# A change to a kernel

A Trainium2 kernel in Tile. Each change is traced through the code before it is run; then its result is given, and at the end why.

## The inputs

From the reference program:

~~~python
D_MODEL = 1024
BATCH = 1
SEQ = 256
DEPTH = 2
GRID_W = 64
CTX_LEN = 256
HEAD_DIM = 128
N_HEADS = D_MODEL // HEAD_DIM
N_KV_HEADS = N_HEADS // 4
Q_GROUP = N_HEADS // N_KV_HEADS
Q_BLOCK = 128
ATTN_SCALE = HEAD_DIM ** -0.5
ROPE_THETA = 10000.0
ROPE_PAIRS = HEAD_DIM // 4
CONV_WIDTH = 31
CONV_CH = D_MODEL
POOL_WINDOWS = (2, 4, 8, 16)
POOL_GROUPS = len(POOL_WINDOWS)
POOL_CH = D_MODEL
POOL_GROUP_CH = POOL_CH // POOL_GROUPS
N_BRANCH = 3
D_FF = 2816
FFN_CONV_WIDTH = 3
N_MOD = 6
ATTN_W = N_HEADS * HEAD_DIM
KV_W = N_KV_HEADS * HEAD_DIM
Q_END = ATTN_W
K_END = Q_END + KV_W
V_END = K_END + KV_W
CONV_END = V_END + 2 * CONV_CH
POOL_END = CONV_END + POOL_CH
D_IN = POOL_END + N_BRANCH * D_MODEL
DEEPNORM_ALPHA = (2 * DEPTH) ** 0.25
DEEPNORM_BETA = (8 * DEPTH) ** -0.25
LN_EPS = 1e-5
RMS_EPS = 1e-6
kernel_name = "hybrid_gated_parallel_diffusion_trunk"
_drawn_inputs = setup_inputs
def setup_inputs(seed: int = 0) -> dict:
    key = jax.random.key(seed)
    ks = iter(jax.random.split(key, 32))
    def nrm(shape, scale):
        return jax.random.normal(next(ks), shape, jnp.float32) * scale
    L = DEPTH
    D = D_MODEL
    return {
        'x': nrm((BATCH, SEQ, D), 1.0),
        'c': nrm((BATCH, D), 1.0),
        'ctx': nrm((BATCH, CTX_LEN, D), 1.0),
        'c_ctx': nrm((D,), 1.0),
        'w_ada': nrm((L, D, N_MOD * D), 0.5 * D ** -0.5),
        'b_ada': nrm((L, N_MOD * D), 0.02),
        'w_in': nrm((L, D, D_IN), D ** -0.5),
        'b_in': nrm((L, D_IN), 0.02),
        'q_gain': 1.0 + nrm((L, HEAD_DIM), 0.02),
        'k_gain': 1.0 + nrm((L, HEAD_DIM), 0.02),
        'conv_dw_w': nrm((L, CONV_WIDTH, CONV_CH), CONV_WIDTH ** -0.5),
        'conv_dw_b': nrm((L, CONV_CH), 0.02),
        'conv_ln_g': 1.0 + nrm((L, CONV_CH), 0.02),
        'conv_ln_b': nrm((L, CONV_CH), 0.02),
        'conv_pw_w': nrm((L, CONV_CH, D), CONV_CH ** -0.5),
        'conv_pw_b': nrm((L, D), 0.02),
        'pool_w': nrm((L, POOL_GROUPS, POOL_GROUP_CH, POOL_GROUP_CH), POOL_GROUP_CH ** -0.5),
        'pool_scale': 1.0 + nrm((L, POOL_CH), 0.1),
        'w_out': nrm((L, D, D), DEEPNORM_BETA * D ** -0.5),
        'b_out': nrm((L, D), 0.02),
        'ln1_g': 1.0 + nrm((L, D), 0.02),
        'ln1_b': nrm((L, D), 0.02),
        'ln2_g': 1.0 + nrm((L, D), 0.02),
        'ln2_b': nrm((L, D), 0.02),
        'w_up': nrm((L, D, 2 * D_FF), D ** -0.5),
        'ffn_dw_w': nrm((L, FFN_CONV_WIDTH, D_FF), FFN_CONV_WIDTH ** -0.5),
        'ffn_dw_b': nrm((L, D_FF), 0.02),
        'w_down': nrm((L, D_FF, D), DEEPNORM_BETA * D_FF ** -0.5),
    }
def setup_inputs(seed=0):
    import zlib
    import numpy as np
    out = dict(_drawn_inputs(seed))
    spreads = {}
    factors = {'ctx': 8.0,
     'c_ctx': 4.779,
     'b_ada': 5.272,
     'b_in': 8.0,
     'q_gain': 8.0,
     'k_gain': 8.0,
     'conv_dw_b': 8.0,
     'conv_ln_g': 53.038,
     'conv_ln_b': 49.801,
     'conv_pw_b': 37.945,
     'pool_scale': 7.399,
     'b_out': 22.359,
     'ffn_dw_b': 22.582}
    for name, (base, spread) in spreads.items():
        noise = np.random.default_rng([zlib.crc32(name.encode()), seed]).standard_normal(out[name].shape)
        drawn = base * np.exp(spread * noise) if base else spread * noise
        out[name] = jnp.asarray(drawn.astype(out[name].dtype))
    for name, factor in factors.items():
        out[name] = (out[name] * factor).astype(out[name].dtype)
    return out
~~~

## The kernel

This version passes the check below.

~~~python
from contextlib import ExitStack
import concourse.bass as bass
import concourse.tile as tile
from concourse import mybir
from concourse._compat import with_exitstack
F32 = mybir.dt.float32
F32R = mybir.dt.float32r
AF = mybir.ActivationFunctionType
ALU = mybir.AluOpType
AX = mybir.AxisListType
P = 128
DEPTH = 2
D = 1024
KT = 8
SEQ = 256
NTOK = 512
NH = 8
HD = 128
DFF = 2816
FT = 22
KTAPS = 31
Q_END, K_END, V_END = 1024, 1280, 1536
CONV_END, POOL_END = 3584, 4608
ALPHA = float((2 * DEPTH) ** 0.25)
LN_EPS = 1e-5
RMS_EPS = 1e-6
WINDOWS = (2, 4, 8, 16)
CH = 1024
NW = 4
NRAW = 8
LA = 8
LS = 2
NSLOT = 54
NFF = 3
QLATE = 1
FLUSH = (12, 12)
LATER = 1
HEAD_AT = (0, 1, 3, 4, 6, 7, 9, 10)
MIX_AT = 4
GRP = 2
NADA = ((0, 0), (0, 0))
TAPS_LATER = 60
NTAPS = ((12, 6, 12, 1000), (10, 6, 10, 1000))
_VEC = [
    ("b_in", 60), ("b_ada", 48), ("dw_b", 8), ("cln_g", 8), ("cln_b", 8), ("pw_b", 8),
    ("pscale", 8), ("b_out", 8), ("ln1_g", 8), ("ln1_b", 8), ("ln2_g", 8), ("ln2_b", 8),
    ("fdw_b", 22), ("fdw_w", 66), ("dw_w", 248),
]
VOFF = {}
_o = 0
for _n, _w in _VEC:
    VOFF[_n] = _o
    _o += _w
NV = _o
_ADA = {
    (0, "mix"): ((0, 2), (0, 4), (0, 3)), (0, "up"): ((0, 5), (1, 1), (1, 0)),
    (1, "mix"): ((1, 2), (1, 4), (1, 3)), (1, "up"): ((1, 5),),
}
def _spread(main, extra):
    res, n = [], 0
    for i, x in enumerate(main):
        res.append(x)
        while n < len(extra) and n * len(main) < (i + 1) * len(extra):
            res.append(extra[n])
            n += 1
    return res
def weight_order(l):
    o = [("conv", l, j, h) for j in range(8) for h in range(2)]
    o += [("k", l, 0), ("k", l, 1), ("v", l, 0), ("v", l, 1)]
    o += [("q", l, i, h) for i in range(4) for h in range(2)]
    for n in range(16):
        b, i = (("g0", "g2", "pool")[n % 3], n // 3) if n < 12 else ("g1", n - 12)
        o += [(b, l, 2 * i), (b, l, 2 * i + 1)]
        if n >= MIX_AT and (n - MIX_AT) % 3 == 0 and n - MIX_AT < 12:
            o.append(("plw", l, (n - MIX_AT) // 3))
    o += [("pw", l, c) for c in range(8)]
    ada = {ph: [("ada", a, m, k) for a, m in _ADA.get((l, ph), ()) for k in range(KT)] for ph in ("mix", "up")}
    n = NADA[l][0]
    o = o[:GRP] + ada["mix"][:n] + _spread(o[GRP:], ada["mix"][n:])
    o += [("wout", l, c) for c in range(8)]
    up = [("up", l, j, h) for j in range(FT) for h in range(2)]
    n = NADA[l][1]
    o += up[:GRP] + ada["up"][:n] + _spread(up[GRP:], ada["up"][n:])
    o += [("down", l, c, p) for c in range(8) for p in range(3)]
    return o
def full_order():
    first = [
        [("ad0", 0, q, 0), ("ad0", 0, q, 1), ("x", 0, 2 * q), ("x", 0, 2 * q + 1), ("ad0", 0, q, 2), ("ad0", 0, q, 3)]
        for q in range(4)
    ]
    o = weight_order(0)
    conv = [x for x in o if x[0] == "conv"][:4]
    res = first[0] + [conv[0]] + first[1][:1] + [conv[1]] + first[1][1:4] + [conv[2]] + first[1][4:5] + [conv[3]] + first[1][5:]
    return res + first[2] + first[3] + [x for x in o if x not in conv] + weight_order(1)
ORDER = full_order()
def width(it):
    if it[0] == "x":
        return 0
    if it[0] == "plw":
        return 512
    if it[0] == "down":
        return (1024, 1024, 768)[it[3]]
    return 1024
OFFSET, _o = {}, 0
for _it in ORDER:
    OFFSET[_it] = _o
    _o += P * width(_it)
NWST = _o
@with_exitstack
def trunk(ctx: ExitStack, tc: tile.TileContext, xT, cT, wst, vec, brow, grow, rope, icnt, ident, out):
    nc = tc.nc
    V, A, G, PE, SP = nc.vector, nc.scalar, nc.gpsimd, nc.tensor, nc.sync
    const = ctx.enter_context(tc.tile_pool(name="const", bufs=1))
    wp = ctx.enter_context(tc.tile_pool(name="wp", bufs=NW))
    sp = ctx.enter_context(tc.tile_pool(name="sp", bufs=1))
    st = ctx.enter_context(tc.tile_pool(name="st", bufs=4))
    pmm = ctx.enter_context(tc.tile_pool(name="pmm", bufs=4, space=bass.MemoryType.PSUM))
    pax = ctx.enter_context(tc.tile_pool(name="pax", bufs=3, space=bass.MemoryType.PSUM))
    pad = ctx.enter_context(tc.tile_pool(name="pad", bufs=1, space=bass.MemoryType.PSUM))
    cnt = [0]
    def uid(name):
        cnt[0] += 1
        return f"{name}{cnt[0]}"
    def S(dt=F32, name="s"):
        return sp.tile([P, 512], dt, tag="s", name=uid(name), bufs=NSLOT)
    def mmb():
        return pmm.tile([P, 512], F32, tag="mm", name=uid("mm"))
    def aux():
        return pax.tile([P, 512], F32, tag="ax", name=uid("ax"))
    def sm(w, name, bufs=None):
        return st.tile([P, w], F32, tag=f"sm_{name}", name=uid(name), bufs=bufs)
    ID = const.tile([P, P], F32, name="ID")
    ct = const.tile([P, KT, 2], F32, name="ct")
    A.dma_start(ct, cT.rearrange("p (k s) -> p k s", s=2))
    A.dma_start(ID, ident)
    vt = [const.tile([P, NV], F32, name=f"vt{l}") for l in range(DEPTH)]
    A.dma_start(vt[0], vec[0])
    ic = const.tile([P, 4, 2, 8], F32, name="ic")
    A.dma_start(ic, icnt.to_broadcast([P, 64]).rearrange("p (g e t) -> p g e t", g=4, e=2))
    mhalf = const.tile([P, 4], F32, name="mhalf")
    V.memset(mhalf, -0.5)
    def col(l, name, j, n=1):
        o = VOFF[name] + j
        return vt[l][:, o:o + n]
    raw, split = {}, {}
    xr = []
    nxt = {"load": 0, "split": 0, "use": 0}
    others = [i for i, it in enumerate(ORDER) if it[0] not in ("ada", "ad0", "x")]
    ahead = [([j for j in others if j > i] + [len(ORDER) - 1] * LS)[LS - 1] for i in range(len(ORDER))]
    def load_to(i):
        while nxt["load"] <= min(i, len(ORDER) - 1):
            it = ORDER[nxt["load"]]
            w, o = width(it), OFFSET[it]
            if it[0] == "x":
                xr.append(S(name="x"))
                SP.dma_start(xr[-1], xT[it[2]])
                nxt["load"] += 1
                continue
            t = wp.tile([P, CH], F32, tag="raw", name=f"raw{nxt['load']}", bufs=NRAW)
            SP.dma_start(t[:, :w], wst[o:o + P * w].rearrange("(p c) -> p c", p=P))
            raw[it] = t
            nxt["load"] += 1
    def split_to(i):
        while nxt["split"] <= min(i, len(ORDER) - 1):
            n = nxt["split"]
            it = ORDER[n]
            nxt["split"] += 1
            load_to(n)
            if it[0] in ("ada", "ad0", "x"):
                continue
            w = width(it)
            hi = wp.tile([P, CH], F32R, tag="hi", name=f"hi{n}")
            lo = wp.tile([P, CH], F32R, tag="lo", name=f"lo{n}")
            r = raw.pop(it)
            A.activation(hi[:, :w], r[:, :w], AF.Copy)
            V.tensor_tensor(lo[:, :w], r[:, :w], hi[:, :w].bitcast(F32), op=ALU.subtract)
            split[it] = (hi, lo)
    def take(it):
        while True:
            i = nxt["use"]
            nxt["use"] += 1
            load_to(i + LA)
            split_to(ahead[i])
            if ORDER[i][0] != "ada" and unfinished:
                unfinished.pop(0)()
            if ORDER[i] == it:
                return raw.pop(it) if it[0] == "ad0" else split.pop(it)
            if ORDER[i][0] == "ada":
                ada(*ORDER[i][1:])
    def take_ada():
        while ORDER[nxt["use"]][0] == "ada":
            i = nxt["use"]
            nxt["use"] += 1
            load_to(i + LA)
            split_to(ahead[i])
            ada(*ORDER[i][1:])
        while unfinished:
            unfinished.pop(0)()
    sc = const.tile([P, KT, 32], F32, name="sc")
    V.memset(sc, 0.0)
    A.activation(sc[:, :, 0:2], ct, AF.Silu)
    mods = {}
    ada_ps = {}
    unfinished = []
    def ada(l, m, k):
        w = raw.pop(("ada", l, m, k))
        if k == 0:
            ada_ps[l, m] = pad.tile([P, 256], F32, tag="ad", name=uid("ad"))
        ps = ada_ps[l, m]
        for j in range(4):
            PE.matmul(
                ps[32 * j:32 * j + 32, :], sc[:, k, :], w[:, j * 256:(j + 1) * 256], start=(k == 0), stop=(k == KT - 1),
            )
        if k == KT - 1:
            del ada_ps[l, m]
            row = sm(256, "adarow", bufs=1)
            V.tensor_copy(row, ps)
            unfinished.append(lambda: ada_end(l, m, row))
    def ada_end(l, m, row):
        pt = aux()
        for b in range(2):
            PE.transpose(pt[:, b * P:(b + 1) * P], row[:, b * P:(b + 1) * P], ID)
        mt = const.tile([P, KT, 2], F32, name=f"mod{l}_{m}")
        V.tensor_tensor(
            mt.rearrange("p (j b) s -> p b j s", b=2),
            pt[:, :256].rearrange("p (b j x) -> p b j x", b=2, j=4)[:, :, :, 0:2],
            col(l, "b_ada", m * 8, 8).rearrange("p (j b) -> p b j", b=2).unsqueeze(3).to_broadcast([P, 2, 4, 2]),
            op=ALU.add,
        )
        mods[l, m] = mt
    def bc2(c):
        return c.unsqueeze(2).to_broadcast([P, KT, 2])
    def mm3(ps, pairs, first=True, last=True):
        n = len(pairs)
        for i, ((lh, ll), (rh, rl)) in enumerate(pairs):
            PE.matmul(ps, lh, rh, start=(first and i == 0), stop=False)
            PE.matmul(ps, lh, rl, start=False, stop=False)
            PE.matmul(ps, ll, rh, start=False, stop=(last and i == n - 1))
    def part(hl, a, b):
        return hl[0][:, a:b], hl[1][:, a:b]
    def lo_of(src, hi, T):
        lo = S(F32R, name="lo")
        V.tensor_tensor(lo[:, :T], src[:, :T], hi[:, :T].bitcast(F32), op=ALU.subtract)
        return lo
    def hilo(src, T):
        hi = S(F32R, name="hi")
        A.activation(hi[:, :T], src[:, :T], AF.Copy)
        return hi, lo_of(src, hi, T)
    def v3(t, ns):
        return t[:, :ns * SEQ].rearrange("p (s t) -> p s t", s=ns)
    def half(s):
        return slice(s * SEQ, (s + 1) * SEQ)
    def mmB(w, src, T, ps=None, s=None):
        ps = mmb() if ps is None else ps
        a, b = (0, T) if s is None else (s * SEQ, (s + 1) * SEQ)
        mm3(ps[:, a:b], [(part(w, k * P, (k + 1) * P), part(src[k], a, b)) for k in range(len(src))])
        return ps
    def mm_by_k(its, src, ks, T, s=None):
        a, b = (0, T) if s is None else (s * SEQ, (s + 1) * SEQ)
        for k in ks:
            for w, ps in its:
                mm3(ps[:, a:b], [(part(w, k * P, (k + 1) * P), part(src[k], a, b))], first=(k == 0), last=(k == KT - 1))
    class Norm:
        def __init__(self):
            self.nat, self.stats = {}, {}
        def feed(self, i, s, pair):
            a = aux()
            for tt in range(2):
                for c2 in range(2):
                    o = s * SEQ + tt * P
                    PE.transpose(a[:, tt * 256 + c2 * P:tt * 256 + (c2 + 1) * P], pair[c2][:, o:o + P], ID)
            n = S(name="nat")
            A.activation(n, a, AF.Copy)
            self.nat[i, s] = n
            for tt in range(2):
                if (s, tt) not in self.stats:
                    self.stats[s, tt] = st.tile([P, 4, 6], F32, tag="bst", name=uid("bst"), bufs=5)
                V.bn_stats(self.stats[s, tt][:, i, :], a[:, tt * 256:(tt + 1) * 256])
        def norm(self, s):
            mv = sm(4, "mv")
            for tt in range(2):
                V.bn_aggr(mv[:, 2 * tt:2 * tt + 2], self.stats[s, tt].rearrange("p a b -> p (a b)"))
            ve, rs = sm(2, "ve"), sm(2, "lrs")
            V.tensor_scalar(ve, mv.rearrange("p (t x) -> p t x", x=2)[:, :, 1], LN_EPS, None, op0=ALU.add)
            G.tensor_tensor(rs, ve, mhalf[:, :2], op=ALU.pow)
            nm = sm(2, "nm")
            V.scalar_tensor_tensor(
                nm, mv.rearrange("p (t x) -> p t x", x=2)[:, :, 0], -1.0, rs, op0=ALU.mult, op1=ALU.mult,
            )
            for i in range(4):
                n = self.nat[i, s]
                for tt in range(2):
                    if i % 2:
                        A.activation(
                            n[:, half(tt)], n[:, half(tt)], AF.Identity, scale=rs[:, tt:tt + 1], bias=nm[:, tt:tt + 1],
                        )
                    else:
                        V.tensor_scalar(
                            n[:, half(tt)], n[:, half(tt)], mv[:, 2 * tt:2 * tt + 1], rs[:, tt:tt + 1],
                            op0=ALU.subtract, op1=ALU.mult,
                        )
        def back(self, i, s):
            a = aux()
            for c2 in range(2):
                for tt in range(2):
                    o = tt * 256 + c2 * P
                    PE.transpose(a[:, c2 * 256 + tt * P:c2 * 256 + (tt + 1) * P], self.nat[i, s][:, o:o + P], ID)
            return a
    class Residual:
        def __init__(self, gmod, xres, ns):
            self.ln, self.gmod, self.xres, self.ns, self.sT = Norm(), gmod, xres, ns, {}
        def feed(self, c, ps, s):
            if c not in self.sT:
                self.sT[c] = S(name="sT")
            V.scalar_tensor_tensor(
                self.sT[c][:, half(s)], ps[:, half(s)], self.gmod[:, c, s:s + 1], self.xres[c][:, half(s)],
                op0=ALU.mult, op1=ALU.add,
            )
            if c % 2:
                self.ln.feed(c // 2, s, (self.sT[c - 1], self.sT[c]))
        def norm(self, s):
            self.ln.norm(s)
        def modulated(self, s, sA, sB, ag, ab, hs, xs, keep=True):
            for i in range(4):
                a = self.ln.back(i, s)
                for c2 in range(2):
                    c = 2 * i + c2
                    if c not in hs:
                        hs[c] = S(F32R, name="hh"), S(F32R, name="hl")
                    hh, hl = hs[c]
                    src = a[:, half(c2)]
                    A.activation(hh[:, half(s)], src, AF.Identity, scale=sA[:, c, s:s + 1], bias=sB[:, c, s:s + 1])
                    t = S(name="h32")
                    V.tensor_scalar(
                        t[:, :SEQ], src, sA[:, c, s:s + 1], sB[:, c, s:s + 1], op0=ALU.mult, op1=ALU.add,
                    )
                    V.tensor_tensor(hl[:, half(s)], t[:, :SEQ], hh[:, half(s)].bitcast(F32), op=ALU.subtract)
                    if keep:
                        if c not in xs:
                            xs[c] = S(name="xr")
                        A.activation(xs[c][:, half(s)], src, AF.Identity, scale=ag[:, c:c + 1], bias=ab[:, c:c + 1])
    def affine(l, name, shift, scale, tag):
        sA = const.tile([P, KT, 2], F32, name=f"sA{tag}")
        sB = const.tile([P, KT, 2], F32, name=f"sB{tag}")
        V.tensor_scalar(sA, scale, 1.0, None, op0=ALU.add)
        V.tensor_tensor(sB, sA, bc2(col(l, name + "_b", 0, 8)), op=ALU.mult)
        V.tensor_tensor(sB, sB, shift, op=ALU.add)
        V.tensor_tensor(sA, sA, bc2(col(l, name + "_g", 0, 8)), op=ALU.mult)
        ag = const.tile([P, KT], F32, name=f"ag{tag}")
        ab = const.tile([P, KT], F32, name=f"ab{tag}")
        V.tensor_scalar(ag, col(l, name + "_g", 0, 8), ALPHA, None, op0=ALU.mult)
        V.tensor_scalar(ab, col(l, name + "_b", 0, 8), ALPHA, None, op0=ALU.mult)
        return sA, sB, ag, ab
    for m in range(2):
        mods[0, m] = const.tile([P, KT, 2], F32, name=f"mod0_{m}")
    one_p = const.tile([P, KT, 2], F32, name="one_p")
    hT = []
    convpre = {}
    ad0_ps = {}
    def ad0(q, kk):
        w = take(("ad0", 0, q, kk))
        if kk == 0:
            ad0_ps[q] = pad.tile([P, 256], F32, tag="ad", name=uid("ad"))
        for k2 in range(2):
            for j in range(4):
                o = k2 * 512 + j * P
                PE.matmul(
                    ad0_ps[q][32 * j:32 * j + 32, :P], sc[:, 2 * kk + k2, :], w[:, o:o + P],
                    start=(kk + k2 == 0), stop=(kk + k2 == 4),
                )
    def ad0_end(q):
        row = sm(256, "adarow", bufs=1)
        V.tensor_copy(row[:, :P], ad0_ps[q][:, :P])
        pt = aux()
        PE.transpose(pt[:, :P], row[:, :P], ID)
        hk = slice(2 * q, 2 * q + 2)
        for m in (1, 0):
            o = 64 * (1 - m)
            V.tensor_tensor(
                mods[0, m][:, hk, :], pt[:, o:o + 64].rearrange("p (j x) -> p j x", j=2)[:, :, 0:2],
                col(0, "b_ada", m * 8 + 2 * q, 2).unsqueeze(2).to_broadcast([P, 2, 2]), op=ALU.add,
            )
        V.tensor_scalar(one_p[:, hk, :], mods[0, 1][:, hk, :], 1.0, None, op0=ALU.add)
        for k in (2 * q, 2 * q + 1):
            hi, h32 = S(F32R, name="hi"), S(name="h32")
            for s in range(2):
                sh, sl = mods[0, 0][:, k, s:s + 1], one_p[:, k, s:s + 1]
                A.activation(hi[:, half(s)], xr[k][:, half(s)], AF.Identity, scale=sl, bias=sh)
                V.tensor_scalar(h32[:, half(s)], xr[k][:, half(s)], sl, sh, op0=ALU.mult, op1=ALU.add)
            hT.append((hi, lo_of(h32, hi, NTOK)))
    for kk in range(4):
        ad0(0, kk)
    ad0_end(0)
    for q in range(4):
        for i in range(4):
            it = ("conv", 0, i // 2, i % 2)
            if q == 0:
                convpre[it] = take(it), mmb()
            mm_by_k([convpre[it]], hT, (2 * q, 2 * q + 1), NTOK)
            if q < 3:
                ad0(q + 1, i)
        if q < 3:
            ad0_end(q + 1)
    xres = None
    later = []
    for l in range(DEPTH):
        last = l == DEPTH - 1
        ns = 1 if last else 2
        T = ns * SEQ
        nt = T // P
        mixctx = ExitStack()
        mp = mixctx.enter_context(tc.tile_pool(name=f"mix{l}", bufs=1))
        bg = []
        def run_bg(phase):
            with tc.high_priority(offset=-TAPS_LATER):
                for _ in range(min(NTAPS[l][phase], len(bg))):
                    bg.pop(0)()
        gl, H = {}, {}
        cln = Norm()
        def taps(j):
            def first():
                H[j] = S(name="H")
                V.tensor_scalar(
                    H[j][:, :T], gl[j][:, :T], col(l, "dw_w", 15 * 8 + j), col(l, "dw_b", j), op0=ALU.mult, op1=ALU.add,
                )
            def tap(k):
                d = k - 15
                a, b = max(0, -d), min(SEQ, SEQ - d)
                h, g = v3(H[j], ns), v3(gl[j], ns)
                V.scalar_tensor_tensor(
                    h[:, :, a:b], g[:, :, a + d:b + d], col(l, "dw_w", k * 8 + j), h[:, :, a:b], op0=ALU.mult, op1=ALU.add,
                )
            fs = [first]
            for k in range(KTAPS):
                if k != 15:
                    fs.append(lambda k=k: tap(k))
            return fs
        def cfeed(j):
            for s in range(ns):
                cln.feed(j // 2, s, (H[j - 1], H[j]))
        if l == 1:
            convpre = {it: (w, mmb()) for it, (w, _) in convpre.items()}
            mm_by_k(convpre.values(), hT, range(KT), T)
        for j in range(8):
            pa, pg = (
                convpre[it][1] if it in convpre else mmB(take(it), hT, T) for it in (("conv", l, j, 0), ("conv", l, j, 1))
            )
            sg = S(name="sg")
            A.activation(sg[:, :T], pg[:, :T], AF.Sigmoid, bias=col(l, "b_in", 12 + 8 + j))
            gl[j] = S(name="gl")
            V.scalar_tensor_tensor(
                gl[j][:, :T], pa[:, :T], col(l, "b_in", 12 + j), sg[:, :T], op0=ALU.add, op1=ALU.mult,
            )
            if j % 2:
                for f0, f1 in zip(taps(j - 1), taps(j)):
                    bg += [f0, f1]
                bg.append(lambda j=j: cfeed(j))
            run_bg(0)
            if j == 3:
                gr = mp.tile([P, 4, P], F32, name="gr")
                A.dma_start(gr, grow[l:l + 1, :].to_broadcast([P, 512]).rearrange("p (a d) -> p a d", a=4))
                rt = S(name="rt").rearrange("p (a t d) -> p a t d", a=2, t=2)
                A.dma_start(rt, rope.rearrange("p (a t d) -> p a t d", a=2, t=2))
                gc = mp.tile([P, 2, 2, 2, P], F32, name="gc")
                for a in range(2):
                    for b in range(2):
                        G.tensor_tensor(
                            gc[:, a, b], rt[:, b], gr[:, 2 * a + b:2 * a + b + 1, :].to_broadcast([P, 2, P]), op=ALU.mult,
                        )
                if l == 0:
                    A.dma_start(vt[1], vec[1])
            if j == LATER:
                while later:
                    later.pop(0)()
        def natural(its, boff, nts):
            bq = mp.tile([P, 256], F32, tag="bq", name=uid("bq"), bufs=2)
            A.dma_start(bq, brow[l:l + 1, boff:boff + 256].to_broadcast([P, 256]))
            ws = [take(it) for it in its]
            res = []
            for tp in range(nts // 2):
                ps = mmb()
                for tt in range(2):
                    t0 = (2 * tp + tt) * P
                    mm3(
                        ps[:, tt * 256:(tt + 1) * 256],
                        [(part(hT[k], t0, t0 + P), part(ws[k // 4], (k % 4) * 256, (k % 4 + 1) * 256)) for k in range(KT)],
                    )
                sb = S(name="nat")
                V.tensor_tensor(
                    sb.rearrange("p (t n) -> p t n", t=2), ps.rearrange("p (t n) -> p t n", t=2),
                    bq.unsqueeze(1).to_broadcast([P, 2, 256]), op=ALU.add,
                )
                res.append(sb)
            return res
        def sumsq(sb):
            sq = S(name="sq")
            ss = sm(4, "ss")
            for i in range(4):
                A.activation(sq[:, i * HD:(i + 1) * HD], sb[:, i * HD:(i + 1) * HD], AF.Square, accum_out=ss[:, i:i + 1])
            return ss
        def rotate(sb, tp, which):
            x4 = sb.rearrange("p (t h d) -> p t h d", t=2, h=2)
            o = S(name="rot")
            o4 = o.rearrange("p (t h d) -> p t h d", t=2, h=2)
            if tp == 0:
                cg = gc[:, which, 0].unsqueeze(2).to_broadcast([P, 2, 2, P])
                sgn = gc[:, which, 1].unsqueeze(2).to_broadcast([P, 2, 2, P])
                b = S(name="rotb")
                b4 = b.rearrange("p (t h d) -> p t h d", t=2, h=2)
                G.tensor_tensor(b4[:, :, :, 0:64], x4[:, :, :, 64:128], sgn[:, :, :, 0:64], op=ALU.mult)
                G.tensor_tensor(b4[:, :, :, 64:128], x4[:, :, :, 0:64], sgn[:, :, :, 64:128], op=ALU.mult)
                V.tensor_tensor(o4, x4, cg, op=ALU.mult)
                V.tensor_tensor(o, o, b, op=ALU.add)
            else:
                g = gr[:, 2 * which:2 * which + 1, :].to_broadcast([P, 4, P])
                V.tensor_tensor(
                    o.rearrange("p (a d) -> p a d", a=4), sb.rearrange("p (a d) -> p a d", a=4), g, op=ALU.mult,
                )
            return o
        kT = []
        knat = natural([("k", l, 0), ("k", l, 1)], 1024, 4)
        krot = []
        for tp in range(2):
            ss = sumsq(knat[tp])
            rs = sm(4, "krs")
            V.tensor_scalar(ss, ss, 1.0 / HD, RMS_EPS, op0=ALU.mult, op1=ALU.add)
            G.tensor_tensor(rs, ss, mhalf, op=ALU.pow)
            kn = S(name="kn")
            for i in range(4):
                A.activation(kn[:, i * HD:(i + 1) * HD], knat[tp][:, i * HD:(i + 1) * HD], AF.Copy, scale=rs[:, i:i + 1])
            krot.append(rotate(kn, tp, 1))
        run_bg(1)
        vnat = natural([("v", l, 0), ("v", l, 1)], 1280, 4)
        for h in range(2):
            pt = aux()
            for t in range(4):
                PE.transpose(
                    pt[:, t * P:(t + 1) * P], krot[t // 2][:, (t % 2) * 256 + h * P:(t % 2) * 256 + (h + 1) * P], ID,
                )
            kt = S(name="kT")
            A.activation(kt, pt, AF.Copy)
            kT.append(kt)
        run_bg(1)
        qT, rq = {}, {}
        def q_transpose(i, qrot):
            for h2 in range(2):
                pt = aux()
                for t in range(nt):
                    PE.transpose(
                        pt[:, t * P:(t + 1) * P], qrot[t // 2][:, (t % 2) * 256 + h2 * P:(t % 2) * 256 + (h2 + 1) * P], ID,
                    )
                qt = S(name="qT")
                A.activation(qt[:, :T], pt[:, :T], AF.Copy)
                qT[2 * i + h2] = qt
        pend = []
        for i in range(4):
            qn = natural([("q", l, i, 0), ("q", l, i, 1)], 256 * i, nt)
            qrot = []
            for tp in range(nt // 2):
                ss = sumsq(qn[tp])
                r = sm(4, "rq", bufs=9)
                V.tensor_scalar(ss, ss, HD * RMS_EPS, None, op0=ALU.add)
                G.tensor_tensor(r, ss, mhalf, op=ALU.pow)
                rq[i, tp] = r
                qrot.append(rotate(qn[tp], tp, 0))
            pend.append((i, qrot))
            if len(pend) > QLATE:
                q_transpose(*pend.pop(0))
            run_bg(1)
        def softmax(p, ps_s, r):
            mx, nb, rs, ri = sm(1, "mx"), sm(1, "nb"), sm(1, "rs"), sm(1, "ri")
            V.tensor_reduce(mx, ps_s, axis=AX.X, op=ALU.max, negate=True)
            V.tensor_tensor(nb, mx, r, op=ALU.mult)
            A.activation(p, ps_s, AF.Exp, scale=r, bias=nb, accum_out=rs)
            V.reciprocal(ri, rs)
            A.activation(p, p, AF.Copy, scale=ri)
        def attn_probs(h):
            kv = h // 4
            hh = h % 2
            res = {}
            for qt in range(2):
                r = rq[h // 2, 0][:, qt * 2 + hh:qt * 2 + hh + 1]
                s_ps = aux()
                PE.matmul(s_ps, qT[h][:, qt * P:(qt + 1) * P], kT[kv], start=True, stop=True)
                p = S(name="p")
                softmax(p, s_ps, r)
                res[qt] = (p, 0, (0, 1, 2, 3))
            if not last:
                s_ps = aux()
                p = S(name="p")
                for q2 in range(2):
                    PE.matmul(
                        s_ps[:, half(q2)], qT[h][:, (2 + q2) * P:(3 + q2) * P], kT[kv][:, 256:512], start=True, stop=True,
                    )
                for q2 in range(2):
                    softmax(p[:, half(q2)], s_ps[:, half(q2)], rq[h // 2, 1][:, q2 * 2 + hh:q2 * 2 + hh + 1])
                    res[2 + q2] = (p, q2 * 256, (2, 3))
            return res
        def attn_turn(ps_):
            pts = {}
            for qt, (p, c0, kts) in ps_.items():
                if c0 == 0:
                    t_ps = aux()
                    for kt in range(4):
                        PE.transpose(t_ps[:, kt * P:(kt + 1) * P], p[:, kt * P:(kt + 1) * P], ID)
                    pt = S(name="pT")
                    A.activation(pt, t_ps, AF.Copy)
                pts[qt] = pt, c0, kts
            return pts
        def attn_out(h, pts):
            kv = h // 4
            o = aux()
            for qt, (pt, c0, kts) in pts.items():
                for n, kt in enumerate(kts):
                    PE.matmul(
                        o[:, qt * P:(qt + 1) * P],
                        vnat[kt // 2][:, (kt % 2) * 256 + kv * P:(kt % 2) * 256 + (kv + 1) * P],
                        pt[:, c0 + n * P:c0 + (n + 1) * P],
                        start=(n == 0), stop=(n == len(kts) - 1),
                    )
            m = S(name="m")
            V.tensor_tensor(m[:, :T], o[:, :T], gate.pop((0, h))[:, :T], op=ALU.mult)
            mt[h] = m
        mt = {}
        gate = {}
        def gates(b, c):
            ps = mmB(take((f"g{b}", l, c)), hT, T)
            g = S(name="g")
            A.activation(g[:, :T], ps[:, :T], AF.Sigmoid, bias=col(l, "b_in", 36 + 8 * b + c))
            gate[b, c] = g
        def madd(c, src):
            V.tensor_tensor(mt[c][:, :T], mt[c][:, :T], src[:, :T], op=ALU.add)
        def pooled(g):
            w = 2 << g
            res = []
            for c2 in range(2):
                ps = mmB(take(("pool", l, 2 * g + c2)), hT, T)
                u = mp.tile([P, 2, 272], F32, tag="pu", name=uid("pu"), bufs=2)
                V.memset(u[:, :ns, 0:8], 0.0)
                V.memset(u[:, :ns, 264:272], 0.0)
                A.activation(u[:, :ns, 8:264], v3(ps, ns), AF.Identity, bias=col(l, "b_in", 28 + 2 * g + c2))
                cur = u
                for lev in range(g + 1):
                    a = 1 << lev
                    nx = mp.tile([P, 2, 272], F32, tag="pl", name=uid("pl"), bufs=3)
                    lo, hi = a, 272 - (a if lev else 0)
                    sh0, sh1 = (-1, 0) if lev == 0 else (-a // 2, a // 2)
                    V.tensor_tensor(
                        nx[:, :ns, lo:hi], cur[:, :ns, lo + sh0:hi + sh0], cur[:, :ns, lo + sh1:hi + sh1], op=ALU.add,
                    )
                    cur = nx
                o = S(name="pooled")
                V.scalar_tensor_tensor(
                    v3(o, ns), cur[:, :ns, 8:264], 1.0 / w, u[:, :ns, 8:264], op0=ALU.mult, op1=ALU.subtract,
                )
                for s in range(ns):
                    oe = o[:, half(s)].rearrange("p (e t) -> p e t", t=8)[:, ::31, :]
                    ce, ue = (x[:, s, 8:264].rearrange("p (e t) -> p e t", t=8)[:, ::31, :] for x in (cur, u))
                    V.tensor_tensor(oe, ce, ic[:, g], op=ALU.mult)
                    V.tensor_tensor(oe, oe, ue, op=ALU.subtract)
                res.append(hilo(o, T))
            return res
        def mixed(g, pl):
            w = take(("plw", l, g))
            for c2 in range(2):
                c = 2 * g + c2
                ps = mmb()
                mm3(
                    ps[:, :T],
                    [(part(w, k * 256 + c2 * P, k * 256 + c2 * P + P), part(pl[k], 0, T)) for k in range(2)],
                )
                t = S(name="mx")
                V.scalar_tensor_tensor(
                    t[:, :T], ps[:, :T], col(l, "pscale", c), gate.pop((2, c))[:, :T], op0=ALU.mult, op1=ALU.mult,
                )
                madd(c, t)
        state, pls = {}, {}
        for n in range(16):
            if pend:
                q_transpose(*pend.pop(0))
            i, b = (n // 3, (0, 2, "pool")[n % 3]) if n < 12 else (n - 12, 1)
            if b == "pool":
                pls[i] = pooled(i)
            else:
                gates(b, 2 * i)
                gates(b, 2 * i + 1)
            for h in range(NH):
                at = HEAD_AT[h]
                if n == at + 2:
                    attn_out(h, state.pop(h))
                elif n == at + 1:
                    state[h] = attn_turn(state[h])
                elif n == at:
                    state[h] = attn_probs(h)
            if n >= MIX_AT and (n - MIX_AT) % 3 == 0 and n - MIX_AT < 12:
                mixed((n - MIX_AT) // 3, pls.pop((n - MIX_AT) // 3))
            run_bg(2 if n < FLUSH[l] else 3)
        for s in range(ns):
            cln.norm(s)
        cT_ = []
        for i in range(4):
            a = [cln.back(i, s) for s in range(ns)]
            for c2 in range(2):
                c = 2 * i + c2
                hi, sf = S(F32R, name="ch"), S(name="cs")
                for t in (hi, sf):
                    for s in range(ns):
                        A.activation(
                            t[:, half(s)], a[s][:, half(c2)], AF.Silu, scale=col(l, "cln_g", c), bias=col(l, "cln_b", c),
                        )
                cT_.append((hi, lo_of(sf, hi, T)))
        mT = []
        if l == 0:
            xres = []
        its = [(take(("pw", l, c)), mmb()) for c in range(GRP)]
        mm_by_k(its, cT_, range(KT), T)
        for c in range(8):
            ps = its[c][1] if c < GRP else mmB(take(("pw", l, c)), cT_, T)
            if l == 0:
                xres.append(S(name="x"))
                A.dma_start(xres[c], xT[c])
            t = S(name="pwo")
            V.scalar_tensor_tensor(
                t[:, :T], ps[:, :T], col(l, "pw_b", c), gate.pop((1, c))[:, :T], op0=ALU.add, op1=ALU.mult,
            )
            madd(c, t)
            mT.append(hilo(mt[c], T))
        mixctx.close()
        for k in range(KT):
            for s in range(ns):
                gb = sm(1, "gb")
                V.tensor_tensor(gb, mods[l, 2][:, k, s:s + 1], col(l, "b_out", k), op=ALU.mult)
                A.activation(
                    xres[k][:, half(s)], xres[k][:, half(s)], AF.Identity, bias=gb, scale=ALPHA if l == 0 else 1.0,
                )
        aff = affine(l, "ln1", mods[l, 3], mods[l, 4], f"m{l}")
        r = Residual(mods[l, 2], xres, ns)
        hs, xs = {}, {}
        for c in range(4 if ns == 2 else 8):
            ps = mmB(take(("wout", l, c)), mT, T)
            for s in range(ns):
                r.feed(c, ps, s)
        up = [(j, h) for j in range(2) for h in range(2)][:GRP]
        if ns == 2:
            ws = [take(("wout", l, c)) for c in range(4, 8)]
            pss = [mmb() for _ in ws]
            for c in range(4):
                mmB(ws[c], mT, T, pss[c], 0)
                r.feed(4 + c, pss[c], 0)
            r.norm(0)
            for c in range(4):
                mmB(ws[c], mT, T, pss[c], 1)
                r.feed(4 + c, pss[c], 1)
            r.modulated(0, *aff, hs, xs)
            ws = [take(("up", l, j, h)) for j, h in up]
            take_ada()
            its = [(w, mmb()) for w in ws]
            hT2 = [hs[k] for k in range(KT)]
            mm_by_k(its, hT2, range(KT), T, 0)
            r.norm(1)
            r.modulated(1, *aff, hs, xs)
            mm_by_k(its, hT2, range(KT), T, 1)
        else:
            ws = [take(("up", l, j, h)) for j, h in up]
            take_ada()
            r.norm(0)
            r.modulated(0, *aff, hs, xs)
            hT2 = [hs[k] for k in range(KT)]
            its = [(w, mmb()) for w in ws]
            mm_by_k(its, hT2, range(KT), T)
        upps = {x: ps for x, (_, ps) in zip(up, its)}
        xres = [xs[k] for k in range(KT)]
        ffctx = ExitStack()
        fp = ffctx.enter_context(tc.tile_pool(name=f"ff{l}", bufs=1))
        act = {}
        for j in range(FT):
            pa = upps.get((j, 0)) or mmB(take(("up", l, j, 0)), hT2, T)
            pu = upps.get((j, 1)) or mmB(take(("up", l, j, 1)), hT2, T)
            acc = fp.tile([P, 512], F32, tag="acc", name=uid("acc"), bufs=3)
            A.activation(
                acc[:, :T], pa[:, :T], AF.Identity, scale=col(l, "fdw_w", FT + j), bias=col(l, "fdw_b", j),
            )
            a3, p3 = v3(acc, ns), v3(pa, ns)
            V.scalar_tensor_tensor(
                a3[:, :, 1:], p3[:, :, :-1], col(l, "fdw_w", j), a3[:, :, 1:], op0=ALU.mult, op1=ALU.add,
            )
            V.scalar_tensor_tensor(
                a3[:, :, :-1], p3[:, :, 1:], col(l, "fdw_w", 2 * FT + j), a3[:, :, :-1], op0=ALU.mult, op1=ALU.add,
            )
            A.activation(acc[:, :T], acc[:, :T], AF.Silu)
            V.tensor_tensor(acc[:, :T], acc[:, :T], pu[:, :T], op=ALU.mult)
            if j < NFF:
                hi = fp.tile([P, 512], F32R, tag="ah", name=uid("ah"), bufs=NFF)
                lo = fp.tile([P, 512], F32R, tag="al", name=uid("al"), bufs=NFF)
            else:
                hi, lo = S(F32R, name="ah"), S(F32R, name="al")
            A.activation(hi[:, :T], acc[:, :T], AF.Copy)
            V.tensor_tensor(lo[:, :T], acc[:, :T], hi[:, :T].bitcast(F32), op=ALU.subtract)
            act[j] = (hi, lo)
        def down(c, ps, ws, s=None):
            a, b = (0, T) if s is None else (s * SEQ, (s + 1) * SEQ)
            mm3(ps[:, a:b], [(part(ws[j // 8], j % 8 * P, (j % 8 + 1) * P), part(act[j], a, b)) for j in range(FT)])
        r = Residual(mods[l, 5], xres, ns)
        for c in range(KT - (ns == 2)):
            ps = mmb()
            down(c, ps, [take(("down", l, c, p)) for p in range(3)])
            for s in range(ns):
                r.feed(c, ps, s)
        if not last:
            aff = affine(l, "ln2", mods[1, 0], mods[1, 1], "n")
            ws = [take(("down", l, 7, p)) for p in range(3)]
            ps = mmb()
            hs, xs = {}, {}
            down(7, ps, ws, 0)
            r.feed(7, ps, 0)
            r.norm(0)
            down(7, ps, ws, 1)
            convpre = {}
            for j in range(GRP):
                it = ("conv", 1, j // 2, j % 2)
                convpre[it] = take(it), None
            take_ada()
            r.feed(7, ps, 1)
            r.modulated(0, *aff, hs, xs)
            hT = [hs[k] for k in range(KT)]
            xres = [xs[k] for k in range(KT)]
            later.append(lambda r=r: r.norm(1))
            later.append(lambda r=r, aff=aff, hs=hs: r.modulated(1, *aff, hs, {}, keep=False))
        else:
            r.norm(0)
            for i in range(4):
                a = r.ln.back(i, 0)
                for c2 in range(2):
                    c = 2 * i + c2
                    o = S(name="o")
                    A.activation(
                        o[:, :T], a[:, half(c2)], AF.Identity, scale=col(l, "ln2_g", c), bias=col(l, "ln2_b", c),
                    )
                    SP.dma_start(out[c * P:(c + 1) * P, :], o[:, :T])
        ffctx.close()
def _tiles(w):
    import numpy as np
    k, n = w.shape
    return np.ascontiguousarray(w.reshape(k // P, P, n).transpose(1, 0, 2)).reshape(P, -1)
def _lay_out(inp):
    import numpy as np
    a = {k: np.asarray(v) for k, v in inp.items()}
    perm = np.arange(HD).reshape(2, 2, 32).transpose(1, 0, 2).reshape(-1)
    swap = np.concatenate([perm[64:], perm[:64]])
    hperm = np.concatenate([h * HD + perm for h in range(10)])
    x = np.concatenate([a["x"][0], a["ctx"][0]], axis=0)
    xT = np.ascontiguousarray(x.T.reshape(KT, P, NTOK))
    c2 = np.stack([a["c"][0], a["c_ctx"]], axis=1)
    cT = np.ascontiguousarray(c2.reshape(KT, P, 2).transpose(1, 0, 2)).reshape(P, 2 * KT)
    wst = []
    for it in ORDER:
        kind, l = it[:2]
        if kind == "x":
            continue
        if kind == "ad0":
            w = a["w_ada"][l][256 * it[3]:256 * (it[3] + 1)]
            w = np.concatenate([w[:, D * m + 256 * it[2]:D * m + 256 * (it[2] + 1)] for m in (1, 0)], axis=1)
        elif kind == "ada":
            w = a["w_ada"][l][P * it[3]:P * (it[3] + 1), D * it[2]:D * (it[2] + 1)]
        elif kind == "plw":
            w = a["pool_w"][l, it[2]]
        elif kind in ("pw", "wout"):
            w = a["conv_pw_w" if kind == "pw" else "w_out"][l][:, P * it[2]:P * (it[2] + 1)]
        elif kind == "up":
            o = it[3] * DFF + it[2] * P
            w = a["w_up"][l][:, o:o + P]
        elif kind == "down":
            w = a["w_down"][l][D * it[3]:D * (it[3] + 1), it[2] * P:(it[2] + 1) * P]
        else:
            win = a["w_in"][l]
            if kind in ("q", "k", "v"):
                h = it[-1]
                c = {"q": hperm[256 * it[2]:256 * (it[2] + 1)], "k": hperm[Q_END:K_END], "v": np.arange(K_END, V_END)}[kind]
                w = win[512 * h:512 * (h + 1), c]
            else:
                o = {"conv": V_END, "pool": CONV_END, "g0": POOL_END, "g1": POOL_END + D, "g2": POOL_END + 2 * D}[kind]
                o += it[2] * P + (it[3] * D if kind == "conv" else 0)
                w = win[:, o:o + P]
        wst.append(_tiles(w).reshape(-1))
    def cols(v):
        return np.ascontiguousarray(v.reshape(-1, P).T)
    names = {
        "b_ada": "b_ada", "dw_b": "conv_dw_b", "cln_g": "conv_ln_g", "cln_b": "conv_ln_b", "pw_b": "conv_pw_b",
        "pscale": "pool_scale", "b_out": "b_out", "ln1_g": "ln1_g", "ln1_b": "ln1_b", "ln2_g": "ln2_g",
        "ln2_b": "ln2_b", "fdw_b": "ffn_dw_b", "fdw_w": "ffn_dw_w", "dw_w": "conv_dw_w", "b_in": "b_in",
    }
    vec = np.stack([
        np.concatenate([cols(a[names[n]][l].reshape(-1)) for n, _ in _VEC], axis=1) for l in range(DEPTH)
    ])
    brow = np.stack([np.concatenate([a["b_in"][l][hperm], a["b_in"][l][K_END:V_END]]) for l in range(DEPTH)])
    grow = np.stack([
        np.concatenate([a["q_gain"][l][perm], a["q_gain"][l][swap], a["k_gain"][l][perm], a["k_gain"][l][swap]])
        for l in range(DEPTH)
    ])
    f = np.float32
    n = np.arange(SEQ)
    inv = f(10000.0) ** (-np.arange(32, dtype=f) / f(32))
    ang = np.stack([(n // 64).astype(f), (n % 64).astype(f)], axis=1)[:, :, None] * inv
    co, si = np.cos(ang).reshape(SEQ, 64), np.sin(ang).reshape(SEQ, 64)
    C = np.concatenate([co, co], axis=1)
    Sn = np.concatenate([-si, si], axis=1)
    rope = np.stack([C, Sn]).astype(f).reshape(2, 2, P, HD).transpose(2, 0, 1, 3)
    icnt = np.stack([
        1.0 / (np.clip(n - w // 2 + w, 0, SEQ) - np.clip(n - w // 2, 0, SEQ)) for w in WINDOWS
    ]).astype(f).reshape(4, 32, 8)[:, ::31].reshape(1, 64)
    return {
        "xT": xT, "cT": cT, "wst": np.concatenate(wst), "vec": vec, "brow": brow, "grow": grow,
        "rope": np.ascontiguousarray(rope).reshape(P, -1), "icnt": icnt, "ident": np.eye(P, dtype=f),
    }
def kernel(**inputs):
    import numpy as np
    import concourse.bacc as bacc
    from concourse.bass_utils import run_bass_kernel_spmd
    nc = bacc.Bacc("TRN2", target_bir_lowering=False, num_devices=1)
    arrays, args = {}, []
    for name, arr in _lay_out(inputs).items():
        arr = np.ascontiguousarray(arr)
        arrays[f"in_{name}"] = arr
        args.append(nc.dram_tensor(f"in_{name}", arr.shape, mybir.dt.from_np(arr.dtype), kind="ExternalInput").ap())
    args.append(nc.dram_tensor("out_x", (D, SEQ), F32, kind="ExternalOutput").ap())
    with tile.TileContext(nc) as tc:
        trunk(tc, *args)
    r = run_bass_kernel_spmd(nc, [arrays], core_ids=[0])
    return np.ascontiguousarray(r.results[0]["out_x"].T)[None]
~~~

## The check

Each version is built for the chip and then run in the instruction-level simulator with its race detector on. The run must end, and the outputs must be finite and agree with the reference within bounds. A version can fail by a data race, a semaphore race, a deadlock, NaN or inf, wrong values, a read of memory that it has not written, or a refusal by the build. The simulator fills memory that was never written with NaN and refuses most reads of bytes that still belong to an earlier tile. Tile gives a tile its slot at its first write; tiles of one tag take their slots in the order in which the code first writes them, while other ready work may be reordered; a deadlock over slots is found when the kernel is built. The race detector takes semaphore waits and drains, with what follows from them, as order. Queue order serves between TensorE's matmuls and transposes, except in the row-tile case below; on another engine it does not order a compute instruction's write after an earlier compute instruction's read, whatever the distance. It also counts as data races, when nothing orders them, two engines on one PSUM bank and 32-partition quadrant, reads included; two matmuls from different row tiles of one tiling mode into one bank and quadrant; and two Pool instructions in which different Q7 cores both read or both write the same 16 partitions, the cores being counted from each operand's start partition. A wait on an engine's compute instruction covers its earlier compute instructions. Most reads of SBUF or PSUM bytes last written under another tensor's name are refused, padding included.

## Change 1, to the kernel above

~~~diff
--- before.py
+++ after.py
@@ -26,21 +26,23 @@
 RMS_EPS = 1e-6
 WINDOWS = (2, 4, 8, 16)
 CH = 1024
-NW = 4
-NRAW = 8
-LA = 8
-LS = 2
+NW = 5
+NRAW = 7
+LA = 7
+LS = 3
 NSLOT = 54
 NFF = 3
-QLATE = 1
-FLUSH = (12, 12)
+S3 = (1, 1)
+PV3 = (1, 0)
+QLATE = 2
+FLUSH = (13, 14)
 LATER = 1
 HEAD_AT = (0, 1, 3, 4, 6, 7, 9, 10)
 MIX_AT = 4
 GRP = 2
 NADA = ((0, 0), (0, 0))
 TAPS_LATER = 60
-NTAPS = ((12, 6, 12, 1000), (10, 6, 10, 1000))
+NTAPS = ((14, 6, 12, 1000), (12, 6, 12, 1000))
 _VEC = [
     ("b_in", 60), ("b_ada", 48), ("dw_b", 8), ("cln_g", 8), ("cln_b", 8), ("pw_b", 8),
     ("pscale", 8), ("b_out", 8), ("ln1_g", 8), ("ln1_b", 8), ("ln2_g", 8), ("ln2_b", 8),
@@ -246,6 +248,19 @@
         hi = S(F32R, name="hi")
         A.activation(hi[:, :T], src[:, :T], AF.Copy)
         return hi, lo_of(src, hi, T)
+    def maybe_parts(split, src, T):
+        if split:
+            return hilo(src, T)
+        t = S(name="c")
+        A.activation(t[:, :T], src[:, :T], AF.Copy)
+        return t
+    def mm_maybe(ps, pairs):
+        n = len(pairs)
+        if isinstance(pairs[0][0][0], tuple):
+            mm3(ps, [(part(*x), part(*y)) for x, y in pairs])
+        else:
+            for i, ((x, a, b), (y, c, d)) in enumerate(pairs):
+                PE.matmul(ps, x[:, a:b], y[:, c:d], start=(i == 0), stop=(i == n - 1))
     def v3(t, ns):
         return t[:, :ns * SEQ].rearrange("p (s t) -> p s t", s=ns)
     def half(s):
@@ -531,15 +546,15 @@
             krot.append(rotate(kn, tp, 1))
         run_bg(1)
         vnat = natural([("v", l, 0), ("v", l, 1)], 1280, 4)
+        if PV3[l]:
+            vnat = [hilo(v, 512) for v in vnat]
         for h in range(2):
             pt = aux()
             for t in range(4):
                 PE.transpose(
                     pt[:, t * P:(t + 1) * P], krot[t // 2][:, (t % 2) * 256 + h * P:(t % 2) * 256 + (h + 1) * P], ID,
                 )
-            kt = S(name="kT")
-            A.activation(kt, pt, AF.Copy)
-            kT.append(kt)
+            kT.append(maybe_parts(S3[l], pt, 512))
         run_bg(1)
         qT, rq = {}, {}
         def q_transpose(i, qrot):
@@ -549,9 +564,7 @@
                     PE.transpose(
                         pt[:, t * P:(t + 1) * P], qrot[t // 2][:, (t % 2) * 256 + h2 * P:(t % 2) * 256 + (h2 + 1) * P], ID,
                     )
-                qt = S(name="qT")
-                A.activation(qt[:, :T], pt[:, :T], AF.Copy)
-                qT[2 * i + h2] = qt
+                qT[2 * i + h2] = maybe_parts(S3[l], pt, T)
         pend = []
         for i in range(4):
             qn = natural([("q", l, i, 0), ("q", l, i, 1)], 256 * i, nt)
@@ -581,7 +594,7 @@
             for qt in range(2):
                 r = rq[h // 2, 0][:, qt * 2 + hh:qt * 2 + hh + 1]
                 s_ps = aux()
-                PE.matmul(s_ps, qT[h][:, qt * P:(qt + 1) * P], kT[kv], start=True, stop=True)
+                mm_maybe(s_ps, [((qT[h], qt * P, (qt + 1) * P), (kT[kv], 0, 512))])
                 p = S(name="p")
                 softmax(p, s_ps, r)
                 res[qt] = (p, 0, (0, 1, 2, 3))
@@ -589,35 +602,31 @@
                 s_ps = aux()
                 p = S(name="p")
                 for q2 in range(2):
-                    PE.matmul(
-                        s_ps[:, half(q2)], qT[h][:, (2 + q2) * P:(3 + q2) * P], kT[kv][:, 256:512], start=True, stop=True,
-                    )
+                    mm_maybe(s_ps[:, half(q2)], [((qT[h], (2 + q2) * P, (3 + q2) * P), (kT[kv], 256, 512))])
                 for q2 in range(2):
                     softmax(p[:, half(q2)], s_ps[:, half(q2)], rq[h // 2, 1][:, q2 * 2 + hh:q2 * 2 + hh + 1])
                     res[2 + q2] = (p, q2 * 256, (2, 3))
             return res
         def attn_turn(ps_):
-            pts = {}
-            for qt, (p, c0, kts) in ps_.items():
-                if c0 == 0:
+            pts = []
+            for s in range(ns):
+                for k2 in range(2 if s == 0 else 1):
                     t_ps = aux()
-                    for kt in range(4):
-                        PE.transpose(t_ps[:, kt * P:(kt + 1) * P], p[:, kt * P:(kt + 1) * P], ID)
-                    pt = S(name="pT")
-                    A.activation(pt, t_ps, AF.Copy)
-                pts[qt] = pt, c0, kts
+                    for kt in range(2):
+                        for q2 in range(2):
+                            p, c0, kts = ps_[2 * s + q2]
+                            o = c0 + (2 * k2 + kt) * P
+                            PE.transpose(t_ps[:, kt * 256 + q2 * P:kt * 256 + (q2 + 1) * P], p[:, o:o + P], ID)
+                    pts.append((s, kts[2 * k2:2 * k2 + 2], maybe_parts(PV3[l], t_ps, 512)))
             return pts
         def attn_out(h, pts):
             kv = h // 4
             o = aux()
-            for qt, (pt, c0, kts) in pts.items():
-                for n, kt in enumerate(kts):
-                    PE.matmul(
-                        o[:, qt * P:(qt + 1) * P],
-                        vnat[kt // 2][:, (kt % 2) * 256 + kv * P:(kt % 2) * 256 + (kv + 1) * P],
-                        pt[:, c0 + n * P:c0 + (n + 1) * P],
-                        start=(n == 0), stop=(n == len(kts) - 1),
-                    )
+            for s in range(ns):
+                mm_maybe(o[:, half(s)], [
+                    ((vnat[kt // 2], (kt % 2) * 256 + kv * P, (kt % 2) * 256 + (kv + 1) * P), (pt, n * 256, n * 256 + 256))
+                    for s2, kts, pt in pts if s2 == s for n, kt in enumerate(kts)
+                ])
             m = S(name="m")
             V.tensor_tensor(m[:, :T], o[:, :T], gate.pop((0, h))[:, :T], op=ALU.mult)
             mt[h] = m
~~~

### Trace

1. The hunks, in order.
- Constants: `NW` 4→5 (tags "hi", "lo" of `wp`), `NRAW` 8→7 (tag "raw"), `LA` 8→7, `LS` 2→3, new `S3`, `PV3`, `QLATE` 1→2, `FLUSH`, `NTAPS`.
- `maybe_parts`, `mm_maybe`: a hi/lo pair or a single copy in tag "s"; `mm3` or plain matmuls.
- `vnat` split by `hilo` in layer 0; `kT` split from PSUM `pt` in both layers.
- `qT` split from PSUM in both layers: 16 tiles of tag "s" instead of 8.
- Score matmuls through `mm_maybe`.
- `attn_turn`: new layout of `t_ps`, 3 "ax" tiles per head in layer 0, 2 in layer 1; split in layer 0.
- `attn_out`: one accumulation group per 256-column half of `o`.

2. SBUF. Each `wp` slot is [128, 1024] fp32, 4096 bytes per partition. Before: 8+4+4 = 16 slots; after: 7+5+5 = 17, so +4096 bytes. Sum after: `wp` 69632; `sp` 54×2048 = 110592; together 180224. `const`: `ID` 512, `vt` NV = 60+48+80+22+66+248 = 524 columns, 2096 padded to 2112, twice 4224; `sc` 1024; `ic` 256; `ct`, `mhalf`, `one_p` 160; 12 `mod` tiles 768; three `affine` calls at 192 each, 576; total 7520. `st`: `adarow` 1024, `bst` 480, `rq` 288, eleven 32-byte tags ×4 = 1408; total 3200. `mix`: `gr` 2048, `gc` 4096, `bq` 2048, `pu` 4352, `pl` 6528 = 19072. `ff`: 9×2048 = 18432, opened after `mixctx.close()`. Peak 180224+7520+3200+19072 = 210016. The Trainium skill, SBUF — State Buffer, gives about 208 KiB usable: about 2,800 bytes remain. It fits, narrowly.

3. Weight lookahead. `take` splits up to the third splittable item after `i`. Live hi/lo: the items held plus 3. `natural` holds 2 weights: 2+3 = 5 = `NW`. The four `convpre` takes at q == 0 stay live until q == 3; `ahead` then reaches conv items 5, 6, 7, of which only one has a slot. Do waiting splits block? Their raw tiles stay held: at the last `ad0` take (index 27), `load_to(34)`, and items 28.. are conv weights. All 16 `ad0` loads precede them in `ORDER` and are consumed by TensorE, so `hT` completes and the four slots free. `ws = [take(("wout", l, c)) for c in range(4, 8)]` is similar: four held, one more splits, two wait until `mmB(ws[c], mT, T, pss[c], 1)`, whose inputs exist already. Slots go at first write, so no cycle arises here.

4. Operands. `hilo(pt, T)`: `A.activation(hi, pt, AF.Copy)`, then `V.tensor_tensor(lo, pt, hi.bitcast(F32))`. VectorE takes one PSUM input, which the Trainium skill, PSUM — Partial Sum Buffer, sets as the maximum. The two engines read one bank, but the subtract reads `hi`, so it waits on the copy. `isinstance(pairs[0][0][0], tuple)` selects `mm3` for pairs; both operands follow the same flag (`S3` for scores, `PV3` for PV), so F32R meets F32R.

5. Indices of `attn_turn`. s = 0, k2 = 1, kt = 1, q2 = 0: `o` = 0+3×128 = 384, key tile 3, written to columns 256:384; `kts[2:4]` = (2,3). s = 1, k2 = 0, q2 = 1: `c0` = 256, `o` = 256+kt×128, `kts[0:2]` = (2,3). In `attn_out`, `pt[:, n*256:n*256+256]` holds key tile `kts[n]` for both query tiles in order, giving `o[:, half(s)]` 256 token columns. All 512 columns of `t_ps` are written. The s = 0 group ends before the s = 1 group's `start`; matmuls run in program order, and that start clears bits only. Values are right.

6. Tag "s", 54 slots, layer 0. A tile holds its slot from first write to last reader. At the start of the n-loop: `hT` 16 (read by `gates` until n = 15), `kT` 4, `vnat` 4, `qT` up to 16: 40. The conv branch holds per pair `gl`, `H`, then 2 `nat` tiles (ns = 2) that stay until `cln.back`. Tile orders first writes by code position, so the tap schedule matters. `bg` receives 63 entries per pair, 252 in all. Phase 0 pops 14 at j = 1..7: 98. Phase 1: 6 calls ×6 = 36, total 134. Pairs 0 and 1 (126) are done: 4 `nat`. Pair 2 has begun: `gl` 4–7 and `H` 4, 5, six tiles. Conv total 10; base 50, except that heads 4–7 of `qT` arrive late.

7. Running the n-loop in write order.
- Before n = 0: `qT` 0–3 (8), `qrot` of i = 2, 3 (4): 24+12+10 = 46.
- n = 0: `q_transpose(2)` +4−2 = 48; gates(0,0..1) 50; head 0 probs, 3 `p`: 53; `qT[0]` frees 2 once its score matmuls end: 51. Taps to 146.
- n = 1: `q_transpose(3)` writes 4 tiles while both `qrot` are live: after head 6's pair 53; head 7's transposes go to PSUM and release `qrot` before its pair is written: 51+2 = 53. gates(2,0): 54. gates(2,1) needs a 55th slot.

8. What can free a slot then? `hT`, `kT`, `vnat` have readers written later. `qT[1]` frees when head 1's score matmuls finish; these need only "ax" banks: three banks, three `s_ps` tiles, but head 0's `t_ps` tiles come earlier in that tag (h = 0 precedes h = 1). Head 0's transposes need only `t_ps`: three "ax" tiles, all three banks, and they release the three `p`: 51. So gates(2,1) gets a slot, correcting step 7's stall: 52. Then `pT` pairs: six tiles needed, 2 slots free. The first pair takes 54 and frees one bank; head 1's first `s_ps` runs, but `qT[1]` needs all three score tiles and the second has no bank.

9. Can background taps help? `gl[4]`, `gl[5]` free when pair 2's taps finish (entries to 188). The taps write existing `H[4]`, `H[5]` in place, need no new slot, and count as ready work that may be reordered. They release 2 slots: the second `pT` pair is written (54), a second bank frees, head 1's second `s_ps` runs. The third `t_ps` still holds its bank; its pair needs 2 slots. The two score banks wait on softmax, whose `A.activation(p, ps_s, AF.Exp, ...)` writes "s" tiles ordered after the third pair. `H[4]`, `H[5]` free through `cfeed`, which needs later "ax" tiles. `gl[6]`, `gl[7]` need `H[6]`, `H[7]`, written later. `attn_out(0)` needs the third pair. Gates have later readers. A recount of `rt`, `sq`, `kn`, `rotb`, `knat`, `krot`, `qn`, `x`, `h32`, `sg` finds all released before, so they add nothing and give nothing.

10. Remaining places. `rq` keeps 8 tiles in 9 slots. `FLUSH` and `NTAPS` only move taps; phase 3 drains `bg` by n = 13 or 14, ahead of `cln.norm`. Layer 1 has ns = 1 and unsplit `pT`.

11. Weighing. Space fits by about 3 KiB, operands and indices hold. The count in steps 6–9 has tag "s" full in layer 0 at head 0's third `pT` pair, two slots short, in a cycle with the three "ax" banks. The margin is small and rests on a hand count, but the cycle would be found at build, before any run. The forecast is a deadlock over slots; a space refusal ranks second.

Verdict before the run: it deadlocks (chance of passing: 22 in 100).

### Result

The version deadlocked.

~~~text
DeadlockException: Deadlock detected!
Tile pu369_2964 (needed by I-2965, InstMemset from kernel.py::648) is waiting for a slot of tag 'pu' of pool 'mix0' (bufs=2); all of that tag's slots are held by pu273_2441, pu279_2488.
Tile gb698_4949 (needed by I-4950, InstTensorTensor from kernel.py::741) is waiting for a slot of tag 'sm_gb' of pool 'st' (bufs=4); all of that tag's slots are held by gb694_4937, gb695_4940, gb696_4943, gb697_4946.
Tile hi248_2334 (needed by I-2335, InstActivation from kernel.py::249) is waiting for a slot of tag 's' of pool 'sp' (bufs=54); all of that tag's slots are held by H176_1894, H177_1896, g206_2120, g208_2159, g238_2276, g240_2309, gl86_984, gl90_1070, hi112_1366, hi114_1370, hi117_1379, hi11_179, hi120_1388, hi170_1869, hi194_2052, hi197_2061, hi200_2076, hi203_2085, hi232_2232, hi235_2241, hi242_2316, hi245_2325, hi25_311, hi28_319, hi34_391, hi37_399, hi43_475, hi46_483, hi8_171, lo10_177, lo113_1368, lo115_1372, lo118_1381, lo121_1390, lo13_185, lo171_1871, lo195_2054, lo198_2063, lo201_2078 [cut]
Tile ax262_2366 (needed by I-2368, InstMatmult from kernel.py::238) is waiting for a slot of tag 'ax' of pool 'pax' (bufs=3); all of that tag's slots are held by ax247_2329, ax250_2338, ax256_2352.
Tile hi82_2990 (needed by I-2992, InstActivation from kernel.py::177) is waiting for a slot of tag 'hi' of pool 'wp' (bufs=5); all of that tag's slots are held by hi75_2605, hi76_2725, hi78_2758, hi79_2878, hi80_2935.
Tile raw91_3403 (needed by I-3404, InstDMACopy from kernel.py::162) is waiting for a slot of tag 'raw' of pool 'wp' (bufs=7); all of that tag's slots are held by raw82_2876, raw83_2933, raw84_2982, raw86_3097, raw87_3130, raw88_3250, raw90_3289.
If the tiles on a line above must be live at the same time, raise bufs= for their tag or give some of them another tag.
  line 935, in kernel: with tile.TileContext(nc) as tc:
~~~

## Trying a fix

Step 9 found it: `hi248` is head 0's third split, its `t_ps` is `ax247`, `ax250` and `ax256` are head 1's scores, `ax262` waits. A repair can supply "s" slots here and, by a recount, for the next pooled group and turn. The list is cut.

~~~diff
--- before.py
+++ after.py
@@ -31,13 +31,13 @@
 LA = 7
 LS = 3
-NSLOT = 54
-NFF = 3
+NSLOT = 58
+NFF = 1
 S3 = (1, 1)
 PV3 = (1, 0)
-QLATE = 2
+QLATE = 3
 FLUSH = (13, 14)
 LATER = 1
 HEAD_AT = (0, 1, 3, 4, 6, 7, 9, 10)
-MIX_AT = 4
+MIX_AT = 3
 GRP = 2
 NADA = ((0, 0), (0, 0))
@@ -473,13 +473,16 @@
             run_bg(0)
             if j == 3:
-                gr = mp.tile([P, 4, P], F32, name="gr")
+                gr = mp.tile([P, 4, P], F32, tag="pu", name=uid("gr"), bufs=2)
                 A.dma_start(gr, grow[l:l + 1, :].to_broadcast([P, 512]).rearrange("p (a d) -> p a d", a=4))
                 rt = S(name="rt").rearrange("p (a t d) -> p a t d", a=2, t=2)
                 A.dma_start(rt, rope.rearrange("p (a t d) -> p a t d", a=2, t=2))
-                gc = mp.tile([P, 2, 2, 2, P], F32, name="gc")
+                gc = [
+                    mp.tile([P, 2, 2, P], F32, tag="pu", name=uid("gc"), bufs=2),
+                    mp.tile([P, 2, 2, P], F32, tag="pl", name=uid("gc"), bufs=3),
+                ]
                 for a in range(2):
                     for b in range(2):
                         G.tensor_tensor(
-                            gc[:, a, b], rt[:, b], gr[:, 2 * a + b:2 * a + b + 1, :].to_broadcast([P, 2, P]), op=ALU.mult,
+                            gc[a][:, b], rt[:, b], gr[:, 2 * a + b:2 * a + b + 1, :].to_broadcast([P, 2, P]), op=ALU.mult,
                         )
                 if l == 0:
@@ -489,5 +492,5 @@
                     later.pop(0)()
         def natural(its, boff, nts):
-            bq = mp.tile([P, 256], F32, tag="bq", name=uid("bq"), bufs=2)
+            bq = mp.tile([P, 256], F32, tag="pl", name=uid("bq"), bufs=3)
             A.dma_start(bq, brow[l:l + 1, boff:boff + 256].to_broadcast([P, 256]))
             ws = [take(it) for it in its]
@@ -519,6 +522,6 @@
             o4 = o.rearrange("p (t h d) -> p t h d", t=2, h=2)
             if tp == 0:
-                cg = gc[:, which, 0].unsqueeze(2).to_broadcast([P, 2, 2, P])
-                sgn = gc[:, which, 1].unsqueeze(2).to_broadcast([P, 2, 2, P])
+                cg = gc[which][:, 0].unsqueeze(2).to_broadcast([P, 2, 2, P])
+                sgn = gc[which][:, 1].unsqueeze(2).to_broadcast([P, 2, 2, P])
                 b = S(name="rotb")
                 b4 = b.rearrange("p (t h d) -> p t h d", t=2, h=2)
@@ -686,5 +689,5 @@
         state, pls = {}, {}
         for n in range(16):
-            if pend:
+            if pend and n % 3 == 2:
                 q_transpose(*pend.pop(0))
             i, b = (n // 3, (0, 2, "pool")[n % 3]) if n < 12 else (n - 12, 1)
~~~

`gr`, `gc` and `bq` die before the pooling tiles begin, so sharing their slots pays for four "s" slots; the sum stays 210016 bytes. With `NFF = 1` the feed-forward keeps its 209376. Later query transposes and earlier `mixed` calls cap the layer 0 count near 56 of 58, provided `attn_out` runs before the gates behind it. That hand count is the main risk; mixed shapes in one tag are the lesser one. Chance of passing: 77 in 100.

The patched version passed the check.

The pass confirms that the shortage is gone and that the 210016-byte sum fits; it does not confirm the count near 56, any hunk alone, or behaviour on a chip, where it was not run. The patch cures the fault and keeps every split. It gives up overlap: the first `pu` tiles now wait for `gr` and half of `gc`.

## Why change 1 failed

The check's statement decides it: tiles of one tag are first written in code order, and the slot goes with that write. So a `p` tile coded after a split cannot pass it, even when its scores are ready. Before the change `kT`, `vnat`, `qT` and `pT` were single tiles, and the copy out of a `t_ps` bank needed one slot, with no second tile that read the bank. The waits are unsatisfiable as written.

On a chip. The build stops while the instructions are being ordered, so no program exists and nothing reaches a chip.

The trace in hindsight. Steps 8 and 9 decided it, and the message matches their state.

Step 3 is false in "items 28.. are conv weights". `_spread` interleaves `ada`, so items 28, 30 and 34 are `ada` weights and 29, 31, 32, 33 are conv. Its conclusion is unaffected.

Step 10 is false in "phase 3 drains `bg` by n = 13 or 14". In layer 0, 134 of the 252 entries are popped before the n-loop, and ten phase 2 calls of 12 take the other 118, so `bg` is empty after n = 9. In layer 1 it is empty after n = 10. Phase 3 finds nothing to pop, and `bg` is still empty ahead of `cln.norm`.

The result settles step 11's doubt about the hand count. It also supports step 9's assumption that later taps run early, since two `gl` tiles remain. The second-ranked space refusal is absent: the patched version has the same peak sum as step 2 and passes.

To carry over. When a change turns single tiles of a shared tag into hi/lo pairs, recount that tag's live tiles in write order at the peak. Then test whether the PSUM tile being copied out holds a bank that the releasing readers need.
